# A change to a kernel

A Trainium2 kernel in Tile for eight cores. Each change is traced through the code before it is run; then its result is given, and at the end why.

## The inputs

From the reference program:

~~~python
D_MODEL = 1024
BATCH = 1
SEQ = 1024
DEPTH = 1
DEC_BATCH = 1
DEC_SEQ = 256
PAST_LEN = 128
F32 = jnp.float32
HEAD_DIM = 64
MIX_WIDTH = D_MODEL
N_HEADS_A = MIX_WIDTH // (2 * HEAD_DIM)
WIDTH_A = N_HEADS_A * HEAD_DIM
N_HEADS_B = MIX_WIDTH // (2 * HEAD_DIM)
N_KV_B = N_HEADS_B // 4
WIDTH_B = N_HEADS_B * HEAD_DIM
KV_WIDTH_B = N_KV_B * HEAD_DIM
IN_COLS = 3 * WIDTH_A + WIDTH_B + 2 * KV_WIDTH_B
SPLITS = (WIDTH_A, 2 * WIDTH_A, 3 * WIDTH_A, 3 * WIDTH_A + WIDTH_B, 3 * WIDTH_A + WIDTH_B + KV_WIDTH_B)
DILATED_PATTERNS = ((128, 1), (512, 4), (2048, 16))
ROPE_THETA = 500000.0
ROPE_DIMS_A = HEAD_DIM // 4
AXIAL_THETA = 10000.0
GRID_W = 64
Q_BLOCK = 128
N_GROUPS = 4
EXPERTS_PER_GROUP = 8
N_EXPERTS = N_GROUPS * EXPERTS_PER_GROUP
TOP_K_IN_GROUP = 2
D_EXPERT = D_MODEL // 2
MOE_BLOCK = 128
EPS = 1e-6
NEG = -1e30
kernel_name = 'hybrid_dilated_axial_hmoe_encoder'
_drawn_inputs = setup_float32
def setup_float32(seed: int = 0) -> dict:
    key = jax.random.key(0)
    ks = jax.random.split(key, 26)
    D = D_MODEL
    nrm = jax.random.normal
    return {
        'x_prompt': nrm(ks[0], (BATCH, SEQ, D), F32),
        'x_sample': nrm(ks[1], (DEC_BATCH, DEC_SEQ, D), F32),
        'c_prompt': nrm(ks[2], (BATCH, D), F32),
        'c_sample': nrm(ks[3], (DEC_BATCH, D), F32),
        'ln1_g': 1.0 + 0.05 * nrm(ks[4], (DEPTH, D), F32),
        'ln2_g': 1.0 + 0.05 * nrm(ks[5], (DEPTH, D), F32),
        'w_ada': 0.5 * D ** -0.5 * nrm(ks[6], (DEPTH, D, 6 * D), F32),
        'b_ada': 0.02 * nrm(ks[7], (DEPTH, 6 * D), F32),
        'w_in': D ** -0.5 * nrm(ks[8], (DEPTH, D, IN_COLS), F32),
        'w_out': MIX_WIDTH ** -0.5 * nrm(ks[9], (DEPTH, MIX_WIDTH, D), F32),
        'qn_g': 1.0 + 0.05 * nrm(ks[10], (DEPTH, HEAD_DIM), F32),
        'kn_g': 1.0 + 0.05 * nrm(ks[11], (DEPTH, HEAD_DIM), F32),
        'on_a_g': 1.0 + 0.05 * nrm(ks[12], (DEPTH, WIDTH_A), F32),
        'on_b_g': 1.0 + 0.05 * nrm(ks[13], (DEPTH, WIDTH_B), F32),
        'w_rg': D ** -0.5 * nrm(ks[14], (DEPTH, D, N_GROUPS), F32),
        'b_rg': 0.01 * nrm(ks[15], (DEPTH, N_GROUPS), F32),
        'w_re': D ** -0.5 * nrm(ks[16], (DEPTH, D, N_EXPERTS), F32),
        'b_re': 0.01 * nrm(ks[17], (DEPTH, N_EXPERTS), F32),
        'w1': D ** -0.5 * nrm(ks[18], (DEPTH, N_EXPERTS, D, D_EXPERT), F32),
        'w3': D ** -0.5 * nrm(ks[19], (DEPTH, N_EXPERTS, D, D_EXPERT), F32),
        'w2': D_EXPERT ** -0.5 * nrm(ks[20], (DEPTH, N_EXPERTS, D_EXPERT, D), F32),
        'lnf_g': 1.0 + 0.05 * nrm(ks[21], (D,), F32),
        'w_adaf': 0.5 * D ** -0.5 * nrm(ks[22], (D, 2 * D), F32),
        'b_adaf': 0.02 * nrm(ks[23], (2 * D,), F32),
    }
def setup_float32(seed=0):
    import zlib
    import numpy as np
    out = dict(_drawn_inputs(seed))
    spreads = {}
    factors = {'ln1_g': 4.974,
     'ln2_g': 3.299,
     'qn_g': 8.0,
     'kn_g': 8.0,
     'on_a_g': 4.43,
     'on_b_g': 4.625,
     'b_rg': 37.895,
     'b_re': 8.0}
    for name, (base, spread) in spreads.items():
        noise = np.random.default_rng([zlib.crc32(name.encode()), seed]).standard_normal(out[name].shape)
        drawn = base * np.exp(spread * noise) if base else spread * noise
        out[name] = jnp.asarray(drawn.astype(out[name].dtype))
    for name, factor in factors.items():
        out[name] = (out[name] * factor).astype(out[name].dtype)
    return out
def setup_inputs():
    return {k: jnp.asarray(v).astype(jnp.bfloat16) for k, v in setup_float32(0).items()}
~~~

## The kernel

This version passes the check below. Parts that the changes do not touch are left out, as marked.

~~~python
import numpy as np
import concourse.bass as bass
from concourse import mybir
from concourse.kernels.custom_comms.mesh import (
    tile_mesh_allgather_device as mesh_ag,
    tile_mesh_alltoall_device as mesh_a2a,
)
from concourse.replica_groups import get_dma_mask_from_physical, logical_to_physical_core_id
from concourse.libnrt import PhysicalAddress
F32 = mybir.dt.float32
BF16 = mybir.dt.bfloat16
F16 = mybir.dt.float16
# ... lines 13 to 18 left out
RG = [list(range(8))]
AXES = ("core_a", "core_b", "hbm")
EPS = 1e-6
def input_shard_spec():
    e = (None, AXES, None, None)
    return {"w1": e, "w3": e, "w2": e}
def _tables():
# ... lines 26 to 34 left out
    cc, sc = tab(tok % 64, 32, f(10000.0))
    cb = np.concatenate([cr, cr, cc, cc], -1)
# ... lines 37 to 57 left out
def kernel(tc, ins, outs):
# ... lines 59 to 63 left out
    V, S, G, T = nc.vector, nc.scalar, nc.gpsimd, nc.tensor
    def rsqrt(out, in0, scale, eps):
        V.tensor_scalar(out=out, in0=in0, scalar1=scale, scalar2=eps, op0=ALU.mult, op1=ALU.add)
        S.activation(out=out, in_=out, func=ACT.Sqrt)
        V.reciprocal(out=out, in_=out)
    def newton(y, v, t, eng):
        V.tensor_scalar(out=y.bitcast(I32), in0=v.bitcast(I32), scalar1=1, scalar2=None, op0=ALU.logical_shift_right)
        V.tensor_scalar(out=y.bitcast(I32), in0=y.bitcast(I32), scalar1=-1.0, scalar2=1597463007.0, op0=ALU.mult, op1=ALU.add)
        for _ in range(3):
            if eng is V:
                V.scalar_tensor_tensor(out=t, in0=y, scalar=-0.5, in1=y, op0=ALU.mult, op1=ALU.mult)
                V.tensor_tensor(out=t, in0=t, in1=v, op=ALU.mult)
                V.scalar_tensor_tensor(out=y, in0=t, scalar=1.5, in1=y, op0=ALU.add, op1=ALU.mult)
            else:
                eng.tensor_tensor(out=t, in0=y, in1=y, op=ALU.mult)
                eng.tensor_tensor(out=t, in0=t, in1=v, op=ALU.mult)
                eng.tensor_scalar(out=t, in0=t, scalar1=-0.5, scalar2=1.5, op0=ALU.mult, op1=ALU.add)
                eng.tensor_tensor(out=y, in0=y, in1=t, op=ALU.mult)
    h2all = nc.dram_tensor("h2all", [1280, 1024], F16)
    pbuf = nc.dram_tensor("pbuf", [1408, 1024], BF16)
    from contextlib import ExitStack
    with ExitStack() as top:
        pp = top.enter_context(tc.tile_pool(name="pp", bufs=1))
# ... lines 87 to 92 stand in the diff
            return ps.tile(shape, dt, tag="o", name="ps_o")
        qk_cm = tc.tile_pool(name="qk", bufs=1)
        qk = qk_cm.__enter__()
        p1_cm = tc.tile_pool(name="p1", bufs=1)
        p1 = p1_cm.__enter__()
        misc = pp.tile([128, 129], F32, name="misc")
        nc.scalar.dma_start(out=misc[:], in_=misc_d[:, 0:129])
        ct = pp.tile([128, 2, 8], BF16, name="ct")
        nc.sync.dma_start(out=ct[:, 0, :], in_=ins["c_prompt"][0].rearrange("(p k) -> p k", k=8))
# ... lines 102 to 110 left out
        pid = nc.sync.partition_id()
# ... lines 112 to 114 left out
        def load_mod(q):
            src = w_ada if q < 6 else w_adaf
            base = (q if q < 6 else q - 6) * 1024
            nc.sync.dma_start(out=wa[:, :, q, :], in_=src[:, :, ds(pid * 128 + base, 128)])
        vrow = pp.tile([24, 128], BF16, name="vrow")
        V.memset(vrow[:], 0.0)
        r128 = lambda a: a.rearrange("(r j) -> r j", j=128)
        nc.sync.dma_start(out=vrow[0:6, :], in_=ins["b_ada"][0].rearrange("(q n) -> q n", n=1024)[:, ds(pid * 128, 128)])
        nc.sync.dma_start(out=vrow[6:8, :], in_=ins["b_adaf"].rearrange("(q n) -> q n", n=1024)[:, ds(pid * 128, 128)])
# ... lines 124 to 129 left out
        kv = pid // 4
        def load_W():
            for i, off in enumerate((pid * 64, pid * 64 + 512, pid * 64 + 1536, kv * 64 + 2048, pid * 64 + 1024, kv * 64 + 2176)):
# ... lines 133 to 138 left out
        identF = misc[:, 0:128]
# ... lines 140 to 145 left out
        gown = pp.tile([64, 2], BF16, name="gown")
        for h, name in enumerate(("on_a_g", "on_b_g")):
            nc.sync.dma_start(out=gown[:, h : h + 1], in_=ins[name][0][ds(pid * 64, 64)].rearrange("(j o) -> j o", o=1))
        gsc = pp.tile([65, 2], F32, name="gsc")
        G.memset(gsc[:], 1.0)
        G.tensor_copy(out=gsc[0:64, :], in_=gown[:])
        rope = p1.tile([128, rope_np.shape[1]], F32, name="rope")
        nc.sync.dma_start(out=rope[:], in_=rope_d[:, :])
        gq = p1.tile([128, 2, 64], BF16, name="gq")
        nc.sync.dma_start(out=gq[:, 0, :], in_=ins["qn_g"][0:1, :].to_broadcast([128, 64]))
        nc.sync.dma_start(out=gq[:, 1, :], in_=ins["kn_g"][0:1, :].to_broadcast([128, 64]))
# ... lines 157 to 160 left out
        Wr = pp.tile([128, 8, 36], BF16, name="Wr")
        nc.sync.dma_start(out=Wr[:, :, 0:4], in_=ins["w_rg"][0].rearrange("(k p) n -> p k n", p=128))
        nc.sync.dma_start(out=Wr[:, :, 4:36], in_=ins["w_re"][0].rearrange("(k p) n -> p k n", p=128))
        brow = pp.tile([1, 36], BF16, name="brow")
# ... lines 165 to 167 left out
        tc.keep_in_program_order(G.memset(zero[:], 0.0))
        for i in range(11):
            nc.sync.dma_start(out=pbuf[i * 128 : (i + 1) * 128, :], in_=zero[:])
        identB = pp.tile([128, 128], BF16, name="identB")
        V.tensor_copy(out=identB[:], in_=identF)
        identH = pp.tile([128, 128], F16, name="identH")
        V.tensor_copy(out=identH[:], in_=identF)
        triH = pp.tile([128, 128], F16, name="triH")
        G.tensor_copy(out=triH[:], in_=triF)
        iotaH = pp.tile([128, 128], F16, name="iotaH")
        G.tensor_copy(out=iotaH[:], in_=iotaF)
        onesH = pp.tile([128, 128], F16, name="onesH")
# ... lines 180 to 183 left out
        V.tensor_copy(out=selH[:], in_=selF)
        tselH = pp.tile([12, 4, 80], F16, name="tselH")
        G.tensor_copy(out=tselH[:].rearrange("p q t -> p (q t)"), in_=tselF)
        tg = pp.tile([128, 10, 4, 3], F16, name="tg")
        G.tensor_copy(out=tg[:, :, :, 0], in_=tokidF.unsqueeze(2).to_broadcast([128, 10, 4]))
        cf = pp.tile([128, 16], F32, name="cf")
        ctv = ct[:].rearrange("p s k -> p (s k)")
        S.activation(out=cf[:], in_=ctv, func=ACT.Exp, scale=-1.0)
        V.tensor_scalar_add(cf[:], cf[:], 1.0)
        V.reciprocal(out=cf[:], in_=cf[:])
# ... lines 194 to 196 left out
        V.tensor_copy(out=cs4[:, :, 0:2], in_=cfv)
# ... lines 198 to 201 left out
        V.tensor_copy(out=vec[:], in_=pv[:])
        modc = pp.tile([128, 8, 8, 2], F32, name="modc")
        def do_mod(q0, q1):
# ... lines 205 to 212 left out
            pr = ps_o([2 * n, 128])
# ... lines 214 to 225 left out
        SH1, SC1, G1, SH2, SC2, G2, SHF, SCF = range(8)
# ... lines 227 to 257 left out
        V.tensor_copy(out=gqf[:, 0, :], in_=gq[:, 0, :])
# ... lines 259 to 262 left out
        V.tensor_copy(out=sv[:, :, 0, :], in_=gv[:, :, 1, :])
        V.tensor_copy(out=sv[:, :, 1, :], in_=gv[:, :, 0, :])
# ... lines 265 to 287 left out
        def rope_calc(t0):
# ... lines 289 to 321 left out
            pr = proj[:, t0:t1, 0:256].rearrange("p t (h g d) -> p t h g d", h=2, g=2)
            stg = qk.tile([128, n, 2, 3, 2, 64], F16, tag="stg", bufs=2, name="stg")
            for h in range(2):
# ... lines 325 to 330 left out
                G.tensor_copy(out=stg[:, :, h, 1, 1, :], in_=stg[:, :, h, 1, 0, :])
            vv = proj[:, t0:t1, 256:384]
            S.copy(out=vh[:, t0:t1, :], in_=vv)
            G.tensor_tensor(out=vl[:, t0:t1, :], in0=vv, in1=vh[:, t0:t1, :], op=ALU.subtract)
            return stg
        def rope_T(t0, stg):
            t1 = t0 + 2
            for h in range(2):
# ... lines 339 to 342 left out
                (S.copy if h else V.tensor_copy)(out=qs[h][:, :, t0 * 128 : t1 * 128], in_=pt[:].rearrange("p a t q -> p a (t q)"))
        order = tc.manual_schedule(engines={mybir.EngineType.PE})
# ... lines 345 to 354 left out
        shh = pp.tile([128, 8, 2], F16, name="shh")
        shl = pp.tile([128, 8, 2], F16, name="shl")
        V.tensor_copy(out=shh[:], in_=modc[:, :, SH1, :])
        V.tensor_sub(shl[:], modc[:, :, SH1, :], shh[:])
        pb = ps_o([2, 384])
# ... lines 360 to 364 left out
        brh = pp.tile([2, 384], F16, name="brh")
        brl = pp.tile([2, 384], F16, name="brl")
        V.tensor_copy(out=brh[:], in_=pb[:])
# ... lines 368 to 371 left out
        for s in range(2):
            pbb = ps_o([128, 384])
            T.matmul(pbb[:], lhsT=selH[:, s * 128 : (s + 1) * 128], rhs=brh[:], start=True, stop=False)
            T.matmul(pbb[:], lhsT=selH[:, s * 128 : (s + 1) * 128], rhs=brl[:], start=False, stop=True)
            S.copy(out=biasb[:, s, :], in_=pbb[:])
# ... lines 377 to 394 left out
        xown = pp.tile([128, 8, 160], BF16, name="xown")
        nc.sync.dma_start(out=xown[:, :, 0:128], in_=xT[:, :, ds(pid * 128, 128)])
        nc.sync.dma_start(out=xown[:, :, 128:160], in_=xT[:, :, ds(pid * 32 + 1024, 32)])
# ... lines 398 to 406 left out
        qkv_out(8, pq)
        rope_T(4, st4)
        mallH = qk.tile([12, 1024], F16, name="mallH")
        S.copy(out=mallH[:], in_=mall[:].rearrange("a r c -> a (r c)"))
        use_mod(2, 8, mall)
        a2 = gain(SC2, 16, "a2")
        st6 = rope_calc(6)
        st8 = rope_calc(8)
# ... lines 415 to 426 stand in the diff
                    nc.sync.dma_start(out=t[:, e, c : c + kk // 4], in_=src[:, c : c + kk // 4])
            return t
        late = top.enter_context(tc.tile_pool(name="late", bufs=1, side="right", reuse_waits="tile"))
        wl_cm = tc.tile_pool(name="wl", bufs=1, side="right", reuse_waits="tile")
        wl = wl_cm.__enter__()
        wo_cm = tc.tile_pool(name="wo", bufs=1, side="right", reuse_waits="tile")
        wo = wo_cm.__enter__()
        at_cm = tc.tile_pool(name="at", bufs=1, reuse_waits="tile")
        at = at_cm.__enter__()
        Wst = []
        for h in range(2):
            t = wo.tile([128, 8, 1024], BF16, name=f"Wout{h}")
            src = ins["w_out"][0][h * 512 : (h + 1) * 512, :].rearrange("(r j) n -> j r n", j=64)
            for r in range(0, 8, 2):
                for d in range(2):
                    nc.sync.dma_start(out=t[d * 64 : d * 64 + 64, r : r + 2], in_=src[:, r : r + 2])
            Wst.append(t)
# ... lines 444 to 459 stand in the diff
                for m in range(8):
                    T.matmul(pc2[:], lhsT=sh2[:, hl, m, :], rhs=Wr[:, m, :], start=False, stop=(hl == 1 and m == 7))
            crow = pp.tile([2, 2, 36], F16, name="crow")
            V.tensor_copy(out=crow[:, 0], in_=pc2[:])
            V.tensor_tensor(out=crow[:, 1], in0=pc2[:], in1=crow[:, 0], op=ALU.subtract)
            pcb = ps_o([128, 2, 36])
            for s in range(2):
                for hl in range(2):
# ... lines 468 to 474 stand in the diff
        def make_row(q, eng):
            pt = ps_s()
            for c in range(2):
                T.matmul(pt[0:80, c * 512 : (c + 1) * 512], lhsT=tselH[:, q, :], rhs=mallR[:, c * 512 : (c + 1) * 512], start=True, stop=True)
            if q == 2:
                V.scalar_tensor_tensor(out=rowb[:, q, :], in0=pt[0:80, :], scalar=1.0, in1=lnfb[:], op0=ALU.add, op1=ALU.mult)
            else:
                eng(out=rowb[:, q, :], in_=pt[0:80, :])
        osend = [at.tile([65, 8, 160], F32, name=f"osend{h}") for h in range(2)]
        lnfb = late.tile([80, 1024], BF16, name="lnfb")
        nc.sync.dma_start(out=lnfb[:], in_=ins["lnf_g"].rearrange("(o n) -> o n", o=1).to_broadcast([80, 1024]))
        epsT = late.tile([128, 1], F32, name="epsT")
        G.memset(epsT[:], EPS)
        onesF = at.tile([128, 128], F32, name="onesF")
        G.memset(onesF[:], 1.0)
        class Q:
            def __init__(self, n, h, t0, i, nk):
                self.n, self.h, self.t0, self.i, self.nk, self.L = n, h, t0, i, nk, nk * 128
            def scores(self):
                h, t0, L = self.h, self.t0, self.L
                self.sc = ps_s()
                qt = slice((t0 + self.i) * 128, (t0 + self.i + 1) * 128)
                for c in range(0, L, 512):
                    w = min(512, L - c)
                    kk = slice(t0 * 128 + c, t0 * 128 + c + w)
                    T.matmul(self.sc[:, c : c + w], lhsT=qs[h][:, 0, qt], rhs=qs[h][:, 2, kk], start=True, stop=False)
                    T.matmul(self.sc[:, c : c + w], lhsT=qs[h][:, 1, qt], rhs=qs[h][:, 2, kk], start=False, stop=True)
            def rowmax(self):
                L = self.L
                self.nm = at.tile([128, 1], F32, tag="nm", bufs=4, name="nm")
                if self.h == 0:
                    mx = at.tile([128, 1], F32, tag="mx", bufs=4, name="mx")
                    sm = at.tile([128, 1024], F32, tag="sm", bufs=2, name="sm")
                    mo = 896 - self.i * 128
                    V.tensor_tensor_reduce(
                        out=sm[:, :L], in0=self.sc[:, :L], in1=mask[:, mo : mo + L], scale=1.0, scalar=-3.0e38, op0=ALU.add, op1=ALU.max, accum_out=mx[:]
                    )
                    self.src = sm
                    V.tensor_scalar_mul(self.nm[:], mx[:], -1.0)
                else:
                    self.src = self.sc
                    V.tensor_reduce(out=self.nm[:], in_=self.sc[:, :L], axis=AX.X, op=ALU.max, negate=True)
            def exp(self):
                self.den = at.tile([128, 1], F32, tag="den", bufs=5, name="den")
                self.p = at.tile([128, 1024], F16, tag="p", bufs=3, name="p")
                S.activation(out=self.p[:, : self.L], in_=self.src[:, : self.L], func=ACT.Exp, bias=self.nm[:], accum_out=self.den[:])
            def inv(self):
                V.reciprocal(out=self.den[:], in_=self.den[:])
# ... lines 523 to 526 left out
            def evac(self):
                self.pT = at.tile([128, 8, 128], F16, tag="pT", bufs=3, name="pT")
                f = S.copy if self.n % 2 else V.tensor_copy
                f(out=self.pT[:, 0 : self.nk], in_=self.pt[:, 0 : self.nk])
            def pv(self):
                hs = slice(self.h * 64, self.h * 64 + 64)
                self.po = ps_o([128, 64])
# ... lines 534 to 536 left out
            def norm(self):
                self.ob = at.tile([128, 65], F32, tag="osb", bufs=4, name="osb")
                V.tensor_scalar_mul(self.ob[:, 0:64], self.po[:], self.den[:])
            def square(self):
                jk = at.tile([128, 64], F32, tag="jk", bufs=1, name="jk")
                S.activation(out=jk[:], in_=self.ob[:, 0:64], func=ACT.Square, accum_out=self.ob[:, 64:65])
            def send(self):
                pt = ps_o([65, 128])
                T.transpose(pt[:], self.ob[:], identF)
                t = self.t0 + self.i
                if t < 8:
                    out, src = osend[self.h][:, t, 0:128], pt[:]
                else:
                    out, src = osend[self.h][:, (t - 8) * 4 : (t - 7) * 4, 128:160], pt[:].rearrange("p (r i) -> p r i", i=32)
                S.activation(out=out, in_=src, func=ACT.Copy, scale=gsc[:, self.h : self.h + 1])
        x2T = late.tile([128, 8, 160], F32, name="x2T")
        class P:
            def __init__(self, h):
                self.h = h
            def exchange(self):
                self.orec = at.tile([65, 8, 160], F32, tag="orec", name="orec")
                mesh_a2a(tc, self.orec[:], osend[self.h][:], replica_groups=RG)
            def split(self):
                o = self.orec
                self.o16 = at.tile([128, 8, 160], F16, tag=("gr" if self.h else "o16"), name="o16")
                if self.h == 0:
                    self.sr = at.tile([65, 160], F32, tag="sr", name="sr")
                    V.tensor_reduce(out=self.sr[64:65, :], in_=o[64:65].rearrange("p r t -> p t r"), axis=AX.X, op=ALU.add)
# ... lines 565 to 569 left out
                for rs in (slice(0, 4), slice(4, 8)):
                    S.copy(out=self.o16[0:64, rs], in_=o[0:64, rs])
                    V.tensor_tensor(out=self.o16[64:128, rs], in0=o[0:64, rs], in1=self.o16[0:64, rs], op=ALU.subtract)
            def rms_row(self):
                if self.h:
                    return
                pss = ps_o([128, 160])
                T.matmul(pss[:], lhsT=onesF[64:65, :], rhs=self.sr[64:65, :], start=True, stop=True)
                v, self.ro, t = (at.tile([128, 160], F32, tag=n, name=n) for n in ("rv", "ro", "rt"))
                V.tensor_scalar(out=v[:], in0=pss[:], scalar1=1.0 / 512, scalar2=EPS, op0=ALU.mult, op1=ALU.add)
                newton(self.ro[:], v[:], t[:], G)
            def rms_tok(self):
                v = at.tile([128, 2], F32, tag="rv2", name="rv2")
                G.memset(v[:], 1.0)
                S.activation(out=v[:, 0:1], in_=self.ss[:, 0:1], func=ACT.Sqrt, scale=1.0 / 512, bias=epsT[:])
                S.activation(out=v[0:32, 1:2], in_=self.ss[0:32, 1:2], func=ACT.Sqrt, scale=1.0 / 512, bias=epsT[0:32])
                V.reciprocal(out=v[:], in_=v[:])
                self.dg = at.tile([128, 160], F32, tag="rv", name="dg")
                V.tensor_scalar_mul(self.dg[:, 0:128], identF, v[:, 0:1])
                V.tensor_scalar_mul(self.dg[0:32, 128:160], identF[0:32, 0:32], v[0:32, 1:2])
# ... lines 590 to 592 left out
                T.matmul(self.ro[:, 128:160], lhsT=onesF[0:32, :], rhs=self.dg[0:32, 128:160], start=True, stop=True)
            def gains(self):
                ro = self.ro
                self.gr = at.tile([128, 8, 160], F32, tag=("osend0" if self.h else "gr"), name="gr")
                for s, (c0, c1) in enumerate(((0, 128), (128, 160))):
                    n = c1 - c0
                    (V if self.h else G).tensor_tensor(
                        out=self.gr[:, :, c0:c1],
                        in0=modc[:, :, G1, s : s + 1].to_broadcast([128, 8, n]),
# ... lines 602 to 611 stand in the diff
                        T.matmul(self.pj[:, m - m0, :], lhsT=Wst[self.h][:, r, m * 128 : (m + 1) * 128], rhs=self.o16[:, r, :], start=(r == 0), stop=(r == 7))
            def add(self):
                ms, gr = self.ms, self.gr
                V.tensor_tensor(out=gr[:, ms], in0=self.pj[:], in1=gr[:, ms], op=ALU.mult)
                V.tensor_tensor(out=x2T[:, ms], in0=gr[:, ms], in1=(x2T if self.h else xown)[:, ms], op=ALU.add)
        tiles = [(0, 0, i, 8) for i in range(2)] + [(h, 8, i, 2) for h in range(2) for i in range(2)]
        tiles += [(0, 0, i, 8) for i in range(2, 8)] + [(1, 0, i, 8) for i in range(8)]
        tiles = [Q(n, *a) for n, a in enumerate(tiles)]
        N = len(tiles)
        P0, P1 = P(0), P(1)
        ET = mybir.EngineType
        w3 = None
        with tc.manual_schedule(engines={ET.PE, ET.Activation, ET.DVE}):
            for j in range(N + 4):
                at_ = lambda d: tiles[j - d] if 0 <= j - d < N else None
                if at_(4):
                    at_(4).square()
# ... lines 629 to 636 left out
                if j == 18:
                    P0.split()
# ... lines 639 to 641 left out
                    at_(0).rowmax()
                if at_(1):
                    at_(1).inv()
                if at_(3):
                    at_(3).norm()
                if at_(4):
                    at_(4).send()
                if j == 18:
                    P0.rms_row()
# ... lines 651 to 668 stand in the diff
            x2h = at.tile([128, 8, 160], F16, tag="sm", bufs=2, name="x2h")
            x2la = at.tile([128, 2, 8, 160], F16, tag="osend1", name="x2la")
            x2l, x2a = x2la[:, 0], x2la[:, 1]
            part = ps_t([128, 3, 76], F32)
            xqt = xsq[:].rearrange("p m (q t) -> p m t q", t=2)
            def after(m0, m1):
                ms = slice(m0, m1)
                last = m1 == 8
                if not last:
                    S.activation(out=xsq[:, ms], in_=x2T[:, ms], func=ACT.Square)
                S.copy(out=x2h[:, ms], in_=x2T[:, ms])
                if last:
                    G.tensor_tensor(out=xsq[:, ms], in0=x2T[:, ms], in1=x2T[:, ms], op=ALU.mult)
                (V if last else G).tensor_tensor(out=x2l[:, ms], in0=x2T[:, ms], in1=x2h[:, ms], op=ALU.subtract)
                for s, (c0, c1) in enumerate(((0, 128), (128, 160))):
                    V.tensor_tensor(out=x2a[:, ms, c0:c1], in0=x2T[:, ms, c0:c1], in1=a2[:, ms, s : s + 1].to_broadcast([128, m1 - m0, c1 - c0]), op=ALU.mult)
            def router_mm(g):
                m0, m1 = groups[g]
                def squares():
                    for j in range(2):
                        for m in range(m0, m1):
                            f = dict(start=m == m0, stop=m == m1 - 1)
                            T.matmul(part[:, g, j : j + 1], lhsT=xsq[:, m, j * 32 : j * 32 + 128], rhs=onesB[:, 0:1], **f)
                        for m in range(m0, m1):
                            f = dict(start=m == m0, stop=m == m1 - 1)
                            T.matmul(part[0:80, g, 74 + j : 75 + j], lhsT=xqt[:, m, j, :], rhs=onesB[:, 0:1], **f)
                def logits():
                    n = m1 - m0
                    for j in range(2):
                        i = 0
                        for m, k in [(m, k) for k in (0, 1) for m in range(m0, m1)] + [(m, 2) for m in range(m0, m1)]:
                            a, hl = ((x2h, 0), (x2h, 1), (x2l, 0))[k]
                            T.matmul(part[:, g, 2 + j * 36 : 38 + j * 36], lhsT=a[:, m, j * 32 : j * 32 + 128], rhs=aWr[:, hl, j, m, :], start=(i == 0), stop=(i == 3 * n - 1))
                            i += 1
                if m1 == 8:
# ... lines 704 to 709 left out
            for i, g in enumerate(groups):
                P1.mm(*g, hook=None if i else P1.rms_spread)
                if i == 0:
                    P1.gains()
                P1.add()
# ... lines 715 to 718 left out
            sums, r2 = late.tile([128, 76], F32, name="sums"), late.tile([128, 4], F32, name="r2")
            pl = sums[:, 2:74].rearrange("p (j e) -> p j e", j=2)
            G.memset(r2[:], 1.0)
            V.tensor_reduce(out=sums[:, 0:74], in_=part[:, :, 0:74].rearrange("p g c -> p c g"), axis=AX.X, op=ALU.add)
            V.tensor_reduce(out=sums[0:80, 74:76], in_=part[0:80, :, 74:76].rearrange("p g c -> p c g"), axis=AX.X, op=ALU.add)
            S.activation(out=r2[:, 0:2], in_=sums[:, 0:2], func=ACT.Sqrt, scale=1.0 / 1024, bias=epsT[:])
            S.activation(out=r2[0:80, 2:4], in_=sums[0:80, 74:76], func=ACT.Sqrt, scale=1.0 / 1024, bias=epsT[0:80])
            V.reciprocal(out=r2[:], in_=r2[:])
            hv = x2a.rearrange("p m (q t) -> p m t q", t=2)
            pth = []
            for t in range(2):
                pt = ps.tile([80, 8, 128], F16, tag="s", name="ps_h")
                for m in range(8):
                    T.transpose(pt[:, m, :], hv[:, m, t, :], identH[:])
                pth.append(pt[:].rearrange("p m d -> p (m d)"))
        wo_cm.__exit__(None, None, None)
        at_cm.__exit__(None, None, None)
        qk_cm.__exit__(None, None, None)
        wl2 = top.enter_context(tc.tile_pool(name="wl2", bufs=1, reuse_waits="tile"))
        mo = top.enter_context(tc.tile_pool(name="mo", bufs=2, reuse_waits="tile"))
# ... lines 739 to 745 stand in the diff
        G.tensor_copy(out=foldB[:], in_=foldF[:])
        x2k = kp.tile([80, 2, 1024], F16, name="x2k")
        x2v = x2T[:].rearrange("p m (q t) -> p m t q", t=2)
        def keep_x2(t):
            pt = ps_s()
            for m in range(8):
                T.transpose(pt[0:80, m * 128 : (m + 1) * 128], x2v[:, m, t, :], identF)
            S.copy(out=x2k[:, t, :], in_=pt[0:80, :])
        sm1 = lambda name, n=1: mid.tile([128, 2, n], F32, name=name)
        lg, gmax, gd, pen, ge, gs = sm1("lg", 36), sm1("gmax"), sm1("gd", 4), sm1("pen", 4), sm1("ge", 4), sm1("gs")
        em, m1, o1, em2, m2, o2, dd, e2, w1g, w2g = (
            sm1(n, k) for n, k in (("em", 32), ("m1", 1), ("o1", 32), ("em2", 32), ("m2", 1), ("o2", 32), ("dd", 1), ("e2", 1), ("w1g", 1), ("w2g", 1))
# ... lines 758 to 762 left out
        wide = lambda a, n: a[:].to_broadcast([128, 2, n])
        router = tc.manual_schedule(engines={ET.PE, ET.Activation, ET.DVE})
        router.__enter__()
        S.activation(out=hrow[:, 0, :], in_=pth[0], func=ACT.Copy, scale=r2[0:80, 2:3])
        S.activation(out=warm[:], in_=identF[0:1, 0:1], func=ACT.Exp)
        for j in range(2):
            V.scalar_tensor_tensor(out=lg[:, j, :], in0=pl[:, j, :], scalar=r2[:, j : j + 1], in1=cbias[:, j, :], op0=ALU.mult, op1=ALU.add)
        V.tensor_reduce(out=gmax[:], in_=gl, axis=AX.X, op=ALU.max)
        V.tensor_tensor(out=gd[:], in0=gl, in1=wide(gmax, 4), op=ALU.subtract)
        S.activation(out=ge[:], in_=gd[:], func=ACT.Exp)
        V.tensor_scalar(out=pen[:], in0=gd[:], scalar1=0.0, scalar2=-1e30, op0=ALU.is_lt, op1=ALU.mult)
        V.tensor_tensor(out=em[:].rearrange("p j (g e) -> p j g e", g=4), in0=el, in1=pen[:].unsqueeze(3).to_broadcast([128, 2, 4, 8]), op=ALU.add)
        V.tensor_reduce(out=m1[:], in_=em[:], axis=AX.X, op=ALU.max)
        V.tensor_tensor(out=o1[:], in0=em[:], in1=wide(m1, 32), op=ALU.is_equal)
        V.scalar_tensor_tensor(out=em2[:], in0=o1[:], scalar=-2e30, in1=em[:], op0=ALU.mult, op1=ALU.add)
        V.tensor_reduce(out=m2[:], in_=em2[:], axis=AX.X, op=ALU.max)
        V.tensor_sub(dd[:], m2[:], m1[:])
        S.activation(out=e2[:], in_=dd[:], func=ACT.Exp)
        V.tensor_tensor(out=o2[:], in0=em2[:], in1=wide(m2, 32), op=ALU.is_equal)
        V.tensor_reduce(out=gs[:], in_=ge[:], axis=AX.X, op=ALU.add)
        V.tensor_tensor(out=hrow[:, 0, :], in0=hrow[:, 0, :], in1=rowb[:, 3, :], op=ALU.add)
        S.activation(out=hrow[:, 1, :], in_=pth[1], func=ACT.Copy, scale=r2[0:80, 3:4])
        V.scalar_tensor_tensor(out=w1g[:], in0=e2[:], scalar=1.0, in1=gs[:], op0=ALU.add, op1=ALU.mult)
        V.reciprocal(out=w1g[:], in_=w1g[:])
        V.tensor_mul(w2g[:], w1g[:], e2[:])
        V.tensor_tensor(out=o1[:], in0=o1[:], in1=wide(w1g, 32), op=ALU.mult)
        V.tensor_tensor(out=o2[:], in0=o2[:], in1=wide(w2g, 32), op=ALU.mult)
        V.tensor_add(o1[:], o1[:], o2[:])
        pg = ps_o([32, 256])
        for j in range(2):
            T.transpose(pg[:, j * 128 : (j + 1) * 128], o1[:, j, :], identF)
        V.tensor_copy(out=gts[:, 0:128], in_=pg[:, 0:128])
        V.tensor_copy(out=gts[:, 128:160], in_=pg[:, 224:256])
        V.tensor_tensor(out=hrow[:, 1, :], in0=hrow[:, 1, :], in1=rowb[:, 3, :], op=ALU.add)
        keep_x2(0)
        router.__exit__(None, None, None)
        gtr = mid.tile([4, 8, 160], F32, name="gtr")
        h2v = h2all[:, :].rearrange("(r q t) d -> t r q d", q=80, t=2)
        with tc.collective(replica_groups=RG, shared_outs=[h2all[:, :], gtr[:]], sems=3) as cc:
            rows = dict(repeat="R p c -> S R p c")
            i0 = cc.remote_dma_broadcast_einops(h2v[0], hrow[:, 0, :], remote_sem=cc.sems[0], **rows)
            i1 = cc.remote_dma_broadcast_einops(gtr[:], gts[:], remote_sem=cc.sems[1], rearrange="R (S e) t -> S e R t")
            i2 = cc.remote_dma_broadcast_einops(h2v[1], hrow[:, 1, :], remote_sem=cc.sems[2], **rows)
            cc.wait_inc(cc.sems[1], i1, acquire=[gtr[:]])
            cc.wait_inc(cc.sems[0], i0, acquire=[h2all[:, :]])
            cc.wait_inc(cc.sems[2], i2, acquire=[h2all[:, :]])
        mkc = pp.tile([128, 10, 4], F16, name="mkc")
        pos = pp.tile([128, 10, 4], F16, name="pos")
        neg = mid.tile([128, 10, 4], F16, name="neg")
        cnt4 = pp.tile([1, 4], F32, name="cnt4")
        cntf = pp.tile([1, 1], F32, name="cntf")
        cnt = pp.tile([1, 1], U32, name="cnt")
        flat = lambda a: a.rearrange("p j e -> p (j e)")
        place = tc.manual_schedule(engines={ET.PE, ET.Activation, ET.DVE})
        place.__enter__()
        pgt = ps_o([128, 10, 4])
        gflat = gtr[:].rearrange("e r t -> e (r t)")
        for j in range(10):
            T.transpose(pgt[:, j, :], gflat[:, j * 128 : (j + 1) * 128], identF[0:4, 0:4])
        V.tensor_scalar(out=mkc[:], in0=pgt[:], scalar1=0.0, scalar2=None, op0=ALU.is_gt)
        V.tensor_scalar(out=neg[:], in0=mkc[:], scalar1=-4096.0, scalar2=4096.0, op0=ALU.mult, op1=ALU.add)
        V.tensor_copy(out=tg[:, :, :, 1], in_=pgt[:])
        V.tensor_copy(out=tg[:, :, :, 2], in_=mkc[:])
        pp_ = ps_o([128, 10, 4])
        T.matmul(flat(pp_[:]), lhsT=triH[:], rhs=flat(mkc[:]), start=True, stop=False)
        for j in range(9):
            T.matmul(pp_[:, j + 1 : 10, :], lhsT=onesH[:], rhs=mkc[:, j, :].unsqueeze(1).to_broadcast([128, 9 - j, 4]), start=False, stop=(j == 8))
        V.tensor_tensor(out=pos[:], in0=pp_[:], in1=neg[:], op=ALU.add)
        make_row(0, S.copy)
        place.__exit__(None, None, None)
        mid_cm.__exit__(None, None, None)
        def count():
            pc = ps_t([1, 40], F32)
            T.matmul(pc[:], lhsT=onesH[:, 0:1], rhs=flat(mkc[:]), start=True, stop=True)
            V.tensor_reduce(out=cnt4[:], in_=pc[:].rearrange("p (j e) -> p e j", e=4), axis=AX.X, op=ALU.add)
# ... lines 838 to 841 left out
        class Slots:
            def __init__(self):
                self.pidx = ps_o([128, 4, 3])
# ... lines 845 to 847 left out
            def find(self, e):
                sall = mo.tile([128, 10, 128], F16, name="sall")
                V.tensor_tensor(
                    out=sall[:],
                    in0=iotaH[:].unsqueeze(1).to_broadcast([128, 10, 128]),
                    in1=pos[:, :, e : e + 1].to_broadcast([128, 10, 128]),
# ... lines 854 to 859 left out
                self.xe[e] = mo.tile([128, 1024], F16, name="xe", bufs=4)
                G.indirect_dma_start(out=self.xe[e][:], out_offset=None, in_=h2all[:, :], in_offset=IO(ap=self.gidx[:, e : e + 1], axis=0))
            def targets(self):
                ix, sif = self.ix, self.sif
                V.tensor_scalar(out=sif[:], in0=ix[:, :, 2], scalar1=-1.0, scalar2=padF, op0=ALU.add, op1=ALU.mult)
                V.tensor_sub(sif[:], ix[:, :, 0], sif[:])
                V.tensor_copy(out=self.sidx[:], in_=sif[:])
        class Expert:
            def __init__(self, sl, e):
                self.sl, self.e = sl, e
            def flip(self):
                pt = ps_t([128, 8, 128], F16)
                for m in range(8):
# ... lines 873 to 898 stand in the diff
        def experts(mid_work=None):
            with tc.manual_schedule(engines={ET.PE, ET.Activation, ET.DVE}):
                sl = Slots()
                sl.find(0)
                if mid_work:
                    mid_work[0]()
                for e in range(1, 3):
                    sl.find(e)
# ... lines 907 to 911 left out
            with tc.manual_schedule(engines={ET.PE, ET.Activation, ET.DVE}):
                x[0].a()
                x[1].flip()
                x[0].b()
                x[1].a()
                x[2].flip()
                x[1].b()
                x[0].down()
                x[2].a()
                x[3].flip()
# ... lines 922 to 929 stand in the diff
            count()
            keep_x2(1)
        over = experts((early, lambda: nc.values_load(cnt[0:1, 0:1], min_val=0, max_val=1280)))
        with tc.If(over > 128):
# ... lines 934 to 940 stand in the diff
            inc = [
                cc.remote_dma_broadcast_einops(arec[t][:], pv2[:, t, :], remote_sem=cc.sems[t], rearrange="R (S g q) c -> S (R q) g c", sizes=dict(g=5, q=16))
                for t in range(2)
            ]
            for t in range(2):
# ... lines 946 to 983 stand in the diff
~~~

## The check

Each version is built for the chip and then run in the instruction-level simulator with its race detector on. The run must end, and the outputs must be finite and agree with the reference within bounds. A version can fail by a data race, a semaphore race, a deadlock, NaN or inf, wrong values, a read of memory that it has not written, or a refusal by the build. The simulator fills memory that was never written with NaN and refuses most reads of bytes that still belong to an earlier tile. Tile gives a tile its slot at its first write; tiles of one tag take their slots in the order in which the code first writes them, while other ready work may be reordered; a deadlock over slots is found when the kernel is built.

## Change 1, to the kernel above

~~~diff
--- before.py
+++ after.py
@@ -87,6 +87,8 @@
         ps = top.enter_context(tc.psum_pool(name="ps", bufs=2))
         def ps_s():
             return ps.tile([128, 1024], F32, tag="s", name="ps_s")
+        def ps_s3(shape, dt=F32):
+            return ps.tile(shape, dt, tag="s", name="ps_s3")
         def ps_t(shape, dt):
             return ps.tile(shape, dt, tag="t", name="ps_t")
         def ps_o(shape, dt=F32):
@@ -415,12 +417,13 @@
         warm = pp.tile([1, 1], F32, name="warm")
         tc.keep_in_program_order(S.activation(out=warm[:], in_=identF[0:1, 0:1], func=ACT.Exp))
         p1_cm.__exit__(None, None, None)
-        def wload(pool, name, inner, late=False):
+        def wload(pool, name, inner, late=None):
             t = pool.tile([128, 4, 4096 // inner, inner], BF16, name="sb_" + name)
             kk = 4096 // inner
-            if late:
+            if late is not None:
                 for e in range(4):
-                    tc.keep_in_program_order(G.memset(t[:, e].rearrange("p (c k) n -> p c k n", c=4)[:, :, 0, 0:2], 0.0))
+                    edge = t[0:64, e].rearrange("p (c k) n -> p c k n", c=4)[:, :, 0, 0:2]
+                    tc.keep_in_program_order(G.tensor_copy(out=edge, in_=late[0:64, 0:4, 0:2]))
             for e in range(4):
                 src = ins[name][0][e].rearrange("(k p) n -> p k n", p=128)
                 for c in range(0, kk, kk // 4):
@@ -444,16 +447,17 @@
         w1 = wload(wl, "w1", 512)
         rope_T(6, st6)
         order.__exit__(None, None, None)
+        aWr = late.tile([128, 2, 2, 8, 36], F16, name="aWr")
+        sh2 = pp.tile([128, 2, 8, 2], F16, name="sh2")
+        def fold_router():
+            awf = at.tile([128, 2, 8, 36], F32, tag="sm", bufs=2, name="awf")
+            for s in range(2):
+                G.tensor_tensor(out=awf[:, s], in0=Wr[:], in1=a2[:, :, s : s + 1].to_broadcast([128, 8, 36]), op=ALU.mult)
+            G.tensor_copy(out=aWr[:, 0], in_=awf[:])
+            G.tensor_tensor(out=aWr[:, 1], in0=awf[:], in1=aWr[:, 0], op=ALU.subtract)
+            G.tensor_copy(out=sh2[:, 0], in_=modc[:, :, SH2, :])
+            G.tensor_tensor(out=sh2[:, 1], in0=modc[:, :, SH2, :], in1=sh2[:, 0], op=ALU.subtract)
         def make_router():
-            aWr = late.tile([128, 2, 2, 8, 36], F16, name="aWr")
-            awf = at.tile([128, 2, 8, 36], F32, tag="sm", bufs=2, name="awf")
-            sh2 = pp.tile([128, 2, 8, 2], F16, name="sh2")
-            for s in range(2):
-                V.tensor_tensor(out=awf[:, s], in0=Wr[:], in1=a2[:, :, s : s + 1].to_broadcast([128, 8, 36]), op=ALU.mult)
-            V.tensor_copy(out=aWr[:, 0], in_=awf[:])
-            V.tensor_tensor(out=aWr[:, 1], in0=awf[:], in1=aWr[:, 0], op=ALU.subtract)
-            V.tensor_copy(out=sh2[:, 0], in_=modc[:, :, SH2, :])
-            V.tensor_tensor(out=sh2[:, 1], in0=modc[:, :, SH2, :], in1=sh2[:, 0], op=ALU.subtract)
             pc2 = ps_o([2, 36])
             T.matmul(pc2[:], lhsT=onesB[0:1, 0:2], rhs=brow[:], start=True, stop=False)
             for hl in range(2):
@@ -468,7 +472,7 @@
                     T.matmul(pcb[:, s, :], lhsT=selH[:, s * 128 : (s + 1) * 128], rhs=crow[:, hl], start=(hl == 0), stop=(hl == 1))
             cbias = late.tile([128, 2, 36], F32, name="cbias")
             V.tensor_copy(out=cbias[:], in_=pcb[:])
-            return aWr, cbias
+            return cbias
         rowb = late.tile([80, 4, 1024], F16, name="rowb")
         mallR = rowb[0:12, 1, :]
         G.tensor_copy(out=mallR, in_=mallH[:])
@@ -602,10 +606,12 @@
                         in1=ro[:, c0:c1].unsqueeze(1).to_broadcast([128, 8, n]),
                         op=ALU.mult,
                     )
-            def mm(self, m0, m1, hook=None):
-                self.ms = slice(m0, m1)
-                self.pj = ps_o([128, m1 - m0, 160])
-                for m in range(m0, m1):
+            def mm(self, m0, m1, which=None, hook=None, psum=None):
+                which = range(m0, m1) if which is None else which
+                if m0 in which:
+                    self.pj = (psum or (ps_o if self.h else ps_s3))([128, m1 - m0, 160])
+                    self.ms = slice(m0, m1)
+                for m in which:
                     if hook and m == m0 + 1:
                         hook()
                     for r in range(8):
@@ -651,18 +657,25 @@
                     P0.gains()
                 if at_(1):
                     at_(1).flip()
-                if j == 20:
-                    aWr, cbias = make_router()
+                if j == 4:
+                    fold_router()
+                if j == 10:
+                    cbias = make_router()
+                if j == N:
+                    P0.mm(0, 3, (0,))
+                if j == N + 2:
+                    P0.mm(0, 3, (1, 2))
                 if j == 15:
                     P0.exchange()
-                    w3 = wload(wl, "w3", 512, late=True)
+                    w3 = wload(wl, "w3", 512, late=P0.orec)
             P1.exchange()
             S.activation(out=warm[:], in_=identF[0:1, 0:1], func=ACT.Sqrt)
-            for g in ((0, 3), (3, 6), (6, 8)):
-                P0.mm(*g)
-                if g[0] == 0:
-                    make_row(3, S.copy)
-                P0.add()
+            P0.add()
+            P0.mm(3, 6)
+            P0.add()
+            make_row(3, S.copy)
+            P0.mm(6, 8, psum=ps_o)
+            P0.add()
             P1.split()
             P1.rms_tok()
             xsq = at.tile([128, 8, 160], BF16, tag="sm", bufs=2, name="xsq")
@@ -739,7 +752,7 @@
         kp = top.enter_context(tc.tile_pool(name="kp", bufs=1, reuse_waits="tile"))
         mid_cm = tc.tile_pool(name="mid", bufs=1, reuse_waits="tile")
         mid = mid_cm.__enter__()
-        w2 = wload(wl2, "w2", 1024, late=True)
+        w2 = wload(wl2, "w2", 1024, late=P1.orec)
         foldF = kp.tile([128, 144], F32, name="foldF")
         nc.sync.dma_start(out=foldF[:], in_=misc_d[:, 971:1115])
         foldB = kp.tile([128, 144], BF16, name="foldB")
@@ -873,26 +886,26 @@
                     T.transpose(pt[:, m, :], self.sl.xe[self.e][:, m * 128 : (m + 1) * 128], identH[:])
                 self.xeT = mo.tile([128, 8, 128], F16, name="xeT")
                 (V.tensor_copy if self.e else S.copy)(out=self.xeT[:], in_=pt[:])
-            def up(self, w):
-                pd = ps_o([128, 4, 128])
-                for m in range(4):
+            def up(self, w, pd, ms):
+                for m in ms:
                     for k in range(8):
                         T.matmul(pd[:, m, :], lhsT=w[:, self.e, k, m * 128 : (m + 1) * 128], rhs=self.xeT[:, k, :], start=(k == 0), stop=(k == 7))
-                return pd
             def a(self):
-                pd = self.up(w1)
+                pd = ps_o([128, 4, 128])
+                self.up(w1, pd, range(4))
                 self.sil = mo.tile([128, 4, 128], F32, name="sil")
                 S.activation(out=self.sil[:], in_=pd[:], func=ACT.Silu)
             def b(self):
-                pd = self.up(w3)
+                pd = ps_o([128, 4, 128])
                 self.ac = mo.tile([128, 4, 128], F16, name="ac")
-                V.tensor_tensor(out=self.ac[:], in0=pd[:], in1=self.sil[:], op=ALU.mult)
+                for m in (slice(0, 2), slice(2, 4)):
+                    self.up(w3, pd, range(m.start, m.stop))
+                    V.tensor_tensor(out=self.ac[:, m], in0=pd[:, m], in1=self.sil[:, m], op=ALU.mult)
             def down(self):
                 e, sl = self.e, self.sl
                 py = ps_s()
-                for n in range(2):
-                    for k in range(4):
-                        T.matmul(py[:, n * 512 : (n + 1) * 512], lhsT=self.ac[:, k, :], rhs=w2[:, e, k, n * 512 : (n + 1) * 512], start=(k == 0), stop=(k == 3))
+                for n, k in [(n, k) for ks in ((0, 1), (2, 3)) for n in range(2) for k in ks]:
+                    T.matmul(py[:, n * 512 : (n + 1) * 512], lhsT=self.ac[:, k, :], rhs=w2[:, e, k, n * 512 : (n + 1) * 512], start=(k == 0), stop=(k == 3))
                 ys = mo.tile([128, 1024], BF16, name="ys")
                 S.activation(out=ys[:], in_=py[:], func=ACT.Copy, scale=sl.ix[:, e, 1:2])
                 G.indirect_dma_start(out=pbuf[:, :], out_offset=IO(ap=sl.sidx[:, e : e + 1], axis=0), in_=ys[:], in_offset=None, compute_op=ALU.add)
@@ -922,8 +935,8 @@
                 x[2].b()
                 x[1].down()
                 x[3].a()
+                x[2].down()
                 x[3].b()
-                x[2].down()
                 x[3].down()
             return res
         def early():
@@ -934,7 +947,9 @@
             with tc.For_i(0, 9):
                 V.tensor_scalar_add(pos[:], pos[:], -128.0)
                 experts()
-        fi = top.enter_context(tc.tile_pool(name="fi", bufs=1))
+        wl_cm.__exit__(None, None, None)
+        fi = top.enter_context(tc.tile_pool(name="fi", bufs=1, side="right"))
+        yall = [fi.tile([80, 8, 1024], BF16, name=f"yall{t}") for t in range(2)]
         arec = [fi.tile([128, 5, 1024], BF16, name=f"arec{t}") for t in range(2)]
         pv2 = pbuf[0:1280, :].rearrange("(sq t) d -> sq t d", t=2)
         with tc.collective(replica_groups=RG, shared_outs=[a[:] for a in arec], sems=2) as cc:
@@ -946,38 +961,45 @@
                 cc.wait_inc(cc.sems[t], inc[t], acquire=[arec[t][:]])
         fs = fi.tile([80, 2], F32, name="fs")
         jk = fi.tile([80, 1024], BF16, name="jk")
-        yb = h2all[:, :].bitcast(BF16)
-        y2 = yb.rearrange("(r q t) d -> t r q d", q=80, t=2)
-        with tc.collective(replica_groups=RG, shared_outs=[yb], sems=2) as cc:
+        x3 = [fi.tile([80, 1024], F16, name=f"x3{t}") for t in range(2)]
+        yo = [fi.tile([80, 1024], BF16, name=f"yo{t}") for t in range(2)]
+        def gather(t):
+            for c in (slice(0, 512), slice(512, 1024)):
+                pr = ps_o([80, 512])
+                for g in range(5):
+                    T.matmul(pr[:], lhsT=foldB[:, 64 - 16 * g : 144 - 16 * g], rhs=arec[t][:, g, c], start=(g == 0), stop=(g == 4))
+                V.tensor_tensor(out=x3[t][:, c], in0=pr[:], in1=rowb[:, 0, c], op=ALU.mult)
+        def square(t):
+            V.tensor_tensor(out=x3[t][:], in0=x3[t][:], in1=x2k[:, t, :], op=ALU.add)
+            S.activation(out=jk[:], in_=x3[t][:], func=ACT.Square, accum_out=fs[:, t : t + 1])
+            S.activation(out=fs[:, t : t + 1], in_=fs[:, t : t + 1], func=ACT.Sqrt, scale=1.0 / 1024, bias=epsT[0:80])
+            V.tensor_tensor(out=x3[t][:], in0=x3[t][:], in1=rowb[:, 2, :], op=ALU.mult)
+        def finish(t):
+            V.reciprocal(out=fs[:, t : t + 1], in_=fs[:, t : t + 1])
+            V.tensor_scalar_mul(x3[t][:], x3[t][:], fs[:, t : t + 1])
+            V.tensor_tensor(out=yo[t][:], in0=x3[t][:], in1=rowb[:, 1, :], op=ALU.add)
+        for t in range(2):
+            V.memset(yall[t][:], 0.0)
+        with tc.collective(replica_groups=RG, shared_outs=[y[:] for y in yall], sems=2) as cc:
             with tc.manual_schedule(engines={ET.PE, ET.Activation, ET.DVE}):
-                S.activation(out=warm[:], in_=identF[0:1, 0:1], func=ACT.Sqrt)
+                tc.keep_in_program_order(S.activation(out=warm[:], in_=identF[0:1, 0:1], func=ACT.Sqrt))
                 make_row(2, S.copy)
                 make_row(1, S.copy)
+                gather(0)
+                square(0)
+                gather(1)
+                finish(0)
+                square(1)
+                finish(1)
             for t in range(2):
-                x3 = fi.tile([80, 1024], F16, tag="x3", name="x3")
-                with tc.manual_schedule(engines={ET.PE, ET.Activation, ET.DVE}):
-                    for c in (slice(0, 512), slice(512, 1024)):
-                        pr = ps_o([80, 512])
-                        for g in range(5):
-                            T.matmul(pr[:], lhsT=foldB[:, 64 - 16 * g : 144 - 16 * g], rhs=arec[t][:, g, c], start=(g == 0), stop=(g == 4))
-                        V.tensor_tensor(out=x3[:, c], in0=pr[:], in1=rowb[:, 0, c], op=ALU.mult)
-                    V.tensor_tensor(out=x3[:], in0=x3[:], in1=x2k[:, t, :], op=ALU.add)
-                    S.activation(out=jk[:], in_=x3[:], func=ACT.Square, accum_out=fs[:, t : t + 1])
-                    S.activation(out=fs[:, t : t + 1], in_=fs[:, t : t + 1], func=ACT.Sqrt, scale=1.0 / 1024, bias=epsT[0:80])
-                    V.tensor_tensor(out=x3[:], in0=x3[:], in1=rowb[:, 2, :], op=ALU.mult)
-                    V.reciprocal(out=fs[:, t : t + 1], in_=fs[:, t : t + 1])
-                    yo = fi.tile([80, 1024], BF16, name=f"yo{t}")
-                    V.scalar_tensor_tensor(out=yo[:], in0=x3[:], scalar=fs[:, t : t + 1], in1=rowb[:, 1, :], op0=ALU.mult, op1=ALU.add)
                 for arm in tc.SwitchCoreId([ET.Pool], n=128):
                     rank = arm.logical % 8
                     first = arm.logical - rank
                     home = logical_to_physical_core_id(first)
                     route = lambda r: get_dma_mask_from_physical(logical_to_physical_core_id(first + r), home)
                     to = PhysicalAddress.from_phys(home)
-                    cc.remote_dma(y2[t, rank], yo[:], remote_sem=cc.sems[t], pid=to.pnc, routing_id=to.rid, dma_engine_mask=route(rank))
+                    cc.remote_dma(yall[t][:, rank, :], yo[t][:], remote_sem=cc.sems[t], pid=to.pnc, routing_id=to.rid, dma_engine_mask=route(rank))
                     if rank == 0:
-                        cc.wait_inc(cc.sems[t], sum(route(r).bit_count() for r in range(8)), acquire=[yb])
-                src = yb.rearrange("(r q t) d -> t r q d", q=80, t=2)[t]
-                nc.sync.dma_start(out=outs[0][0].rearrange("(r q t) d -> t r q d", q=64, t=2)[t], in_=src[:, 0:64])
-                nc.scalar.dma_start(out=outs[1][0].rearrange("(r q t) d -> t r q d", q=16, t=2)[t], in_=src[:, 64:80])
-        wl_cm.__exit__(None, None, None)
+                        cc.wait_inc(cc.sems[t], sum(route(r).bit_count() for r in range(8)), acquire=[yall[t][:]])
+                nc.sync.dma_start(out=outs[0][0].rearrange("(r q t) d -> t q r d", q=64, t=2)[t], in_=yall[t][0:64])
+                nc.sync.dma_start(out=outs[1][0].rearrange("(r q t) d -> t q r d", q=16, t=2)[t], in_=yall[t][64:80])
~~~

### Trace

1. The hunks in order:
- `ps_s3`: shaped tile on PSUM tag "s" (bufs=2).
- `wload`: the `late` memset of 128 partitions becomes a Pool copy from a given tile into `t[0:64, e]`.
- `fold_router` takes the folding out of `make_router`, moved from DVE to Pool; touches `aWr`, `sh2`, and `awf` on tag "sm".
- `make_router` returns only `cbias`.
- `P.mm`: `which` and `psum`; P0's `pj` goes on tag "s".
- Loop: fold at j=4, router at j=10, P0.mm at j=20 and 22, w3 behind `P0.orec`; the P0 tail is reordered.
- w2 behind `P1.orec`.
- `up`, `b`, `down` split in halves; the last two experts swap `down` and `b`.
- `wl` closed early, `fi` on the right; new `yall`, two `x3`, two `yo`.
- The final gather goes to SBUF `yall` instead of `h2all`.

2. Shapes in `wload`. w3: inner=512, so `t` is [128,4,8,512]; `(c k)` with c=4 gives k=2, and `[:, :, 0, 0:2]` is [64,4,2]. w2: inner=1024, k=1, again [64,4,2]. `late[0:64, 0:4, 0:2]` of [65,8,160] is [64,4,2]. All are SBUF, F32 to BF16, legal on Pool. Are partitions 64-127 left unwritten? The loads `t[:, e, c : c + kk // 4]` cover all 128 partitions and every k, so the whole tile is written.

3. w3's source. `P0.exchange()` at j=15 creates and fills `orec` before the copy is written down. The h=0 tiles are n=0..3 and 6..11; n=11 sends at j=15, and `at_(4).send()` stands before the exchange. Pool waits for peers' first sends, and the local sends precede the copy. P1's `orec` shares a single slot and needs these four copies finished; they depend on nothing of P1. No circle.

4. w2's source. `late=P1.orec` is read after `at_cm.__exit__`, and `orec` is an `at` tile. Does something overwrite its bytes before the copy? No later printed tile takes tag "orec". The pools opened after the exit (`wl2`, `mo`, `kp`, `mid`) can lie over `at`, but they carry `reuse_waits="tile"`, and a release depends on all accessors of its tile, the late Pool copies included if they are recorded like any accessor. Would w2 itself lie over `orec`? Then its first write would need a release that needs that same write. w2 is 4·4·1024·2 = 32768 B and starts where `qk` began. The `qk` sizes are partly left out. Visible ones are `stg` 2·3072 and `mallH` 2048; the matmul slices imply `qs` at 2·3·1280·2 = 15360 if it lives there, and `vh`/`vl` 5120. That is about 28 KiB before the mask, and `osend0`, `osend1` (5120 B each) were the first `at` tiles in the old order. Overlap looks unlikely, but the printed lines cannot settle it. Whether the builder objects to a tile read past its pool's exit is not shown either. This stays open.

5. `fold_router` at j=4. `awf` is 576·4 = 2304 B in a 4096 B "sm" slot. Order of first writes: sm of n=0,1,2,3, then `awf`, then n=6 (n=4,5 are h=1). `awf` takes n=2's slot, freed by its exp; n=7 takes `awf`'s, freed by the Pool subtract. Pool needs only `Wr`, `a2`, `modc`, all earlier and in SBUF. `aWr` is now an enclosing name, read by `logits`; `sh2` is written at j=4 and read at j=10. Who else needed `aWr` returned? Only `aWr, cbias = make_router()`, which is replaced.

6. P0.mm. At j=20 `which=(0,)` contains m0, so `pj` [128,3,160] is made: 480 fp32, 1920 B, one bank. At j=22 `which=(1,2)` lacks 0, so `pj` and `ms`=0:3 persist until `P0.add()`. Does the start of m=1 clear m=0's sum? It clears bits, not data; the PSUM page of the Trainium skill says so, and m=0 is finished at r=7. Slots of "s": scores end at n=19; `pj` takes n=18's slot, mm(3,6) n=19's, `make_row(3)` the first again after the first add. Inputs: `P0.split()` at j=18 writes `o16` before PE reads it. P1 calls pass `hook=` by keyword and use `ps_o`. No stall cycle appears.

7. `make_router` at j=10: `pc2`, `pcb` pass through the two "o" slots and are each drained on DVE; the neighbours' lines are partly left out. Its inputs are ready by step 5.

8. `b`: `pd` is 4·128·4 = 2048 B, one bank. DVE reads `pd[:, 0:2]` while PE could write m=2: a collision by the skill's bank × quadrant rule. The tracker serialises two engines on one bank within a tensor, so m=2 waits for the first multiply. PE's next matmul needs that DVE instruction, which needs m=0,1 of `pd` and `sil`, not that matmul: no cycle.

9. `down` keeps n=0 and n=1 open together: order (0,0),(0,1),(1,0),(1,1),(0,2),(0,3),(1,2),(1,3). Each n spans 2048 B, its own bank, so one start cannot clear the other's bits. The swapped ending: ac3 takes ac1's slot, read by `x[1].down()` earlier. Fine.

10. `fi` space: yall 32768 + arec 20480 + jk 2048 + x3 4096 + yo 4096 + fs (at most 32) = 63520 B, against w1+w3 = 65536 B just freed on the right. `wo` closed earlier and `late` lies below, so the order is a stack. The last weight reads are in `tc.If`, before the exit. Peers write `arec` over the old weights: `shared_outs` names it, as `gtr` was in a reused pool.

11. Final part. V order: gather 0, square 0, gather 1, finish 0, square 1, finish 1; S: make_rows, square 0, square 1. `finish(0)` needs S's Sqrt of column 0, already issued; nothing on S waits for finish. `make_row(1)` overwrites `rowb[0:12,1]` only after its matmuls read it. The `x3` scaled in F16 adds one rounding.

12. `yall`: every core memsets both before the collective, so all bytes are written and the slot exists before peers write. Rank 0 waits on `sems[t]` with `acquire=[yall[t][:]]` before the sync DMAs; other ranks store zeros where earlier they stored their own `h2all` bytes, so the judged core is rank 0. Sum of mask bits is unchanged. Shapes: outs[0] as `t q r d` is [64,8,1024], equal to `yall[t][0:64]`; outs[1] is [16,8,1024], equal to `[64:80]`.

13. Weighing: nothing printed fails on every schedule. The riskiest access is w2's Pool read of `P1.orec` past the `at` exit, which the per-tile reuse waits close if the accessor is counted and w2 does not lie over `orec`; else a build deadlock or a stale read could follow. A pass is the more likely outcome.

Verdict before the run: it passes the check (chance of passing: 60 in 100).

### Result

The version passed the check.

## Why change 1 passed

A near version failed with a data race:

~~~text
concourse.bass_interp.WorkerRaceCondition: Worker process crashed during simulation: 1 (exit code 1)
Worker 1 raised bass_rust.RaceCondition: Multi-core race on yall0_3498: prior op issued by core 0, current op issued by core 2 (detected on core 0)
WRITE(yall0_3498) without proper synchronization with prior op WRITE(yall0_3498) which is core 0 DVE instruction #313, but this WRITE is only synchronized with core 0 DVE instructions through #311.
Prior Instruction I-3527 : DVE Memset wait:S[DMAHW0_88]>=208 out=[dt.uint32@yall0_3498_set:[[4096, 80], [1, 4096]]] mode=Const constant=0  update:S[DVE_88]++1 layer=timed_kernel
[cut]
~~~

From that version to this one:

~~~diff
--- before.py
+++ after.py
@@ -979,4 +979,6 @@
             V.tensor_scalar_mul(x3[t][:], x3[t][:], fs[:, t : t + 1])
             V.tensor_tensor(out=yo[t][:], in0=x3[t][:], in1=rowb[:, 1, :], op=ALU.add)
+        for t in range(2):
+            V.memset(yall[t][:], 0.0)
         with tc.collective(replica_groups=RG, shared_outs=[y[:] for y in yall], sems=2) as cc:
             with tc.manual_schedule(engines={ET.PE, ET.Activation, ET.DVE}):
@@ -984,6 +986,4 @@
                 make_row(2, S.copy)
                 make_row(1, S.copy)
-                for t in range(2):
-                    V.memset(yall[t][:], 0.0)
                 gather(0)
                 square(0)
~~~

The place most likely to break is `yall`: every core zeroes it with `V.memset(yall[t][:], 0.0)`, and peers then write their 80-row slices into it with `cc.remote_dma(yall[t][:, rank, :], ...)`. A peer's write must come after the receiver's memset. In this version both memsets stand before `with tc.collective(replica_groups=RG, shared_outs=[y[:] for y in yall], sems=2)`, so entering the collective, which makes `shared_outs` ready to peers, covers them.

The near version had the memsets inside the block, after `make_row(1, S.copy)`. Its message says core 2's WRITE on `yall0_3498` is "only synchronized with core 0 DVE instructions through #311", while the prior WRITE, the DVE Memset I-3527, is #313. The collective's readiness therefore covered DVE work up to a point before the memset, and nothing else ordered the pair. The two versions differ only in where those two lines stand.

The deciding rule, that entry covers only local accesses traced before it, comes from the message and that difference, not from a skill page.

After the writes, `acquire=[yall[t][:]]` makes core 0's two `nc.sync.dma_start` reads for that `t` wait for the count; `wait_inc` itself holds no engine.

On a chip. No chip run of this version is shown, and a pass in the simulator leaves that open.

The trace in hindsight. The forecast was right. Step 12 decided it: "every core memsets both before the collective, so all bytes are written and the slot exists before peers write". That names the saving order, but step 13 ranked w2's read as riskiest instead.

Step 11 is false in its engine orders. `make_row(2, S.copy)` takes the `if q == 2` branch and evacuates with `V.scalar_tensor_tensor`, so DVE's order begins with it and ACT has only `make_row(1, S.copy)` of the two. Its claim that nothing on S waits for finish is also too strong: ACT's square 1 waits for DVE's add into `x3[1]`, which stands behind `finish(0)` on DVE. Neither slip hides a cycle, because what `finish(0)` needs from ACT, the Sqrt of column 0 included, stands earlier in ACT's order. Recounted: 63520 B against 65536 B, 2304 B for `awf`, 1920 B for `pj`, 2048 B for `pd` all hold.

The pass settles step 4's doubts for the build and simulator: `late=P1.orec` past `at_cm.__exit__` is accepted, with no deadlock or stale read. Step 4 rested on left-out `qk` sizes and a guess at accessor recording; step 7 leaned on left-out neighbours.

To carry over. When a buffer that peers write by remote DMA is also initialised locally, check that the local write is traced before the `tc.collective` that lists it in `shared_outs`; one placed inside the block was not covered here.
